# Two-layer hybrid attention model with dense and mixture-of-experts feed-forward layers

A Trainium2 kernel in raw Bass, and a series of changes to it. Each change is traced through the code, then its result is given.

Five engine programs run side by side and are ordered only by semaphores; each producer raises a count and each consumer waits for a running total. Two layers mix 320 tokens in three tiles, with weights streamed by the sync engine into a ring of SBUF slots and matmul results passed through three rings of PSUM banks. The last stage loops over pairs of experts: Pool gathers token rows, the tensor engine forms gate and up products in banks 0 to 3, the scalar engine writes the Silu to hs, the vector engine multiplies into hm, and the tensor engine transposes hm and multiplies it down into banks 6 and 7. The scalar engine copies these banks to ye and stores them in the DRAM rows ybuf, 128 rows per expert block. After all stores, Pool gathers two rows per token through pos into cmb, and the vector engine adds them, weighted by gd, to x.

## The inputs

The reference program's inputs, by name, type and shape:

~~~text
x_prompt: float32 [1, 256, 1024]
x_sample: float32 [1, 64, 1024]
state_gla: float32 [2, 1, 4, 48, 96]
state_conv: float32 [2, 1, 2, 256]
cache_k: float32 [2, 1, 128, 4, 2, 48]
cache_v: float32 [2, 1, 128, 4, 96]
g_mix: float32 [2, 1024]
w_in: float32 [2, 1024, 3088]
w_g2: float32 [2, 16, 192]
b_g2: float32 [2, 192]
g_gla: float32 [2, 96]
w_conv: float32 [2, 3, 256]
g_q: float32 [2, 48]
g_k: float32 [2, 48]
lambda_q1: float32 [2, 48]
lambda_k1: float32 [2, 48]
lambda_q2: float32 [2, 48]
lambda_k2: float32 [2, 48]
g_sub: float32 [2, 96]
w_out: float32 [2, 1024, 1024]
g_ffn: float32 [2, 1024]
ffn_w_gate: float32 [1, 1024, 2816]
ffn_w_up: float32 [1, 1024, 2816]
ffn_w_down: float32 [1, 2816, 1024]
w_router: float32 [1, 1024, 8]
moe_w_gate: float32 [1, 8, 1024, 3584]
moe_w_up: float32 [1, 8, 1024, 3584]
moe_w_down: float32 [1, 8, 3584, 1024]
~~~

## The kernel

This version passes the check below. Parts that the changes do not touch are left out, as marked.

~~~python
from contextlib import ExitStack
import numpy as np
import concourse.bass as bass
from concourse import mybir
F32 = mybir.dt.float32
I32 = mybir.dt.int32
U32 = mybir.dt.uint32
ALU = mybir.AluOpType
ACT = mybir.ActivationFunctionType
AX_X = mybir.AxisListType.X
P = 128
D = 1024
KB = D // P
SEQ, DEC, PAST = 256, 64, 128
T = SEQ + DEC
TILES = [(0, 128), (128, 128), (256, 64)]
NT = len(TILES)
CH = 64
CHUNKS = [(0, 0), (0, 64), (1, 0), (1, 64), (2, 0)]
H = 4
DK = 48
DV = 96
HW = 64
GR = 16
DEPTH = 2
EPS = 1e-6
FF = 2816
FB = FF // P
NE = 8
FE = 3584
FC = FE // 512
FEB = FE // P
MAXB = 3
LAM0 = [0.8 - 0.6 * float(np.exp(-0.3 * l)) for l in range(DEPTH)]
SC = DK ** -0.5
QA, KA, VA, GA, RA = 0, 192, 384, 768, 784
BB, CB, HB = 1168, 1424, 1680
QC, KC, VC = 1936, 2320, 2704
CONST = {}
# ... lines 40 to 44 left out
CONST_W = _at
RING = 4
MRING = 6
SLOT = KB * 512
UNITS = []
# ... lines 50 to 56 left out
UNIT = {u: n for n, u in enumerate(UNITS)}
U0 = len(UNITS)
UE = 3 * FC
MSLOT = [(U0 + _i) % RING for _i in range(RING)] + list(range(RING, MRING))
JOBS_A, JOBS_D, JOBS_S = [], [], []
def _norm_jobs(i):
    for t in range(NT):
        JOBS_A.append(("xt", i, t))
        JOBS_D.append(("xt", i, t))
# ... lines 66 to 95 left out
class PsumRing:
    def __init__(self, banks, jobs, full, free):
        self.banks, self.full, self.free = banks, full, free
        self.n = {j: i for i, j in enumerate(jobs)}
        self.count = len(jobs)
    def bank(self, job):
        return self.banks[self.n[job] % len(self.banks)]
    def begin(self, pe, job):
        n = self.n[job]
        if n >= len(self.banks):
            pe.wait_ge(self.free, n - len(self.banks) + 1)
        return self.bank(job)
    def filled(self, job):
        return self.n[job] + 1
    emptied = filled
class Steps:
    def __init__(self, eng, sem):
        self.eng, self.sem, self.n = eng, sem, 0
    def __call__(self, ins):
        ins.then_inc(self.sem, 1)
        self.n += 1
        self.eng.wait_ge(self.sem, self.n)
def build(nc, A, O):
    (y_p, y_s, k_p, v_p, gla_p, conv_p, k_s, v_s, gla_s, conv_s) = O
    hx = nc.dram_tensor("normed_rows", (T, D), F32, kind="Internal").ap()
    ybuf = nc.dram_tensor("expert_rows", (MAXB * NE * P, D), F32, kind="Internal").ap()
    with ExitStack() as ctx:
        def sb(name, shape, dt=F32, stack=ctx):
            return stack.enter_context(nc.sbuf_tensor(name, shape, dt))
        def sem(name):
            return ctx.enter_context(nc.semaphore(name))
        banks = [ctx.enter_context(nc.psum_tensor(f"bank{i}", [P, 512], F32)) for i in range(8)]
# ... lines 128 to 130 left out
        RA_ = PsumRing(banks[0:3], JOBS_A, A_full, A_free)
        RD_ = PsumRing(banks[3:6], JOBS_D, D_full, D_free)
        RS_ = PsumRing(banks[6:8], JOBS_S, S_full, S_free)
# ... lines 134 to 137 left out
        const = sb("const_sb", [P, CONST_W])
        pcol = sb("pcol", [P, 48])
        bc = sb("bc", [P, 960])
        wga = sb("wga", [P, DEPTH, KB, GR])
        wg2 = sb("wg2", [GR, DEPTH, 2, P])
        wr = sb("wr", [P, KB, NE])
        small_ss = sb("small_ss", [P, 18 * DEPTH, 8])
        small_rs = sb("small_rs", [P, 18 * DEPTH, 8])
        half_neg = sb("half_neg", [P, 8])
        zeros = sb("zeros", [P, D])
        CG = sb("CG", [P, DEPTH, 2, NT, DK])
        SG = sb("SG", [P, DEPTH, 2, NT, DK])
        lamt = sb("lamt", [P, 2, DEPTH])
        neglam = sb("neglam", [P, DEPTH])
        def C(name, rows=P):
            a, w = CONST[name]
            return const[0:rows, a:a + w]
        ident = C("ident")
        cc = C("cc").rearrange("p (t d) -> p t d", t=NT)
        ssn = C("ss").rearrange("p (t d) -> p t d", t=NT)
        def gcol(norm):
            at = (norm % 2) * 16 + (norm // 2) * 8
            return pcol[:, at:at + 8]
        def wconv(l, j, b):
            at = 32 + l * 6 + j * 2 + b
            return pcol[:, at:at + 1]
        def bg2(l, pair):
            return pcol[:, 44 + 2 * l + pair:45 + 2 * l + pair]
# ... lines 166 to 170 left out
        def mb(name, shape, dt=F32):
            return sb(name, shape, dt, mix)
        over = ring[:, RING:MRING, :].rearrange("p s n -> p (s n)")
        taken = [0]
        def ov_(*shape):
            n = int(np.prod(shape))
            a = over[:, taken[0]:taken[0] + n]
            taken[0] += n
            assert taken[0] <= (MRING - RING) * SLOT
            names = " ".join("abc"[:len(shape)])
            return a.rearrange(f"p ({names}) -> p {names}", **dict(zip("abc", shape)))
# ... lines 182 to 213 left out
        S = mb("S", [P, len(CHUNKS) + 1, 2, DV])
# ... lines 215 to 228 left out
        M = sb("M", [P, NT, NE])
# ... lines 230 to 239 left out
        G = sb("G", [P, 2, NT, MAXB * P])
        idx = sb("idx", [P, MAXB * NE + 1], U32)
        idc = sb("idc", [P, 1], U32)
        xg = sb("xg", [P, D])
# ... lines 244 to 249 left out
        const_in, prow_in, brow_in, x_in, w_small = sem("const_in"), sem("prow_in"), sem("brow_in"), sem("x_in"), sem("w_small")
        prow_zero, wg2_zero, pool_zero = sem("prow_zero"), sem("wg2_zero"), sem("pool_zero")
        past_in, hist_in, s0_in = sem("past_in"), sem("hist_in"), sem("s0_in")
        ring_full = [sem(f"ring_full{i}") for i in range(RING)]
        mring_full = [sem(f"mring_full{i}") for i in range(MRING)]
        unit_used = sem("unit_used")
        bcast_ready, tables_ready, lam_exp = sem("bcast_ready"), sem("tables_ready"), sem("lam_exp")
        rows_sq, ss_ready, rs_ready = sem("rows_sq"), sem("ss_ready"), sem("rs_ready")
        xhat_ready = sem("xhat_ready")
        sq_ready = sem("sq_ready")
        ln_ready, d_ready, exps_ready, gk_ready = sem("ln_ready"), sem("d_ready"), sem("exps_ready"), sem("gk_ready")
        rope_ready, att_ready, state_ready, conv_ready = sem("rope_ready"), sem("att_ready"), sem("state_ready"), sem("conv_ready")
        era_ready, ya_ready, yc_ready = sem("era_ready"), sem("ya_ready"), sem("yc_ready")
        nm_ready, am_ready = sem("nm_ready"), sem("am_ready")
        zero_out = sem("zero_out")
        k_out, v_out, st_out, cv_out, y_out = sem("k_out"), sem("v_out"), sem("st_out"), sem("cv_out"), sem("y_out")
        hx_out, gate_in, gate_out, M_ready = sem("hx_out"), sem("gate_in"), sem("gate_out"), sem("M_ready")
        G_ready, G_used, idx_ready, pairs_ready, pos_ready = sem("G_ready"), sem("G_used"), sem("idx_ready"), sem("pairs_ready"), sem("pos_ready")
        idc_ready, xg_in, ye_out, rows_out = sem("idc_ready"), sem("xg_in"), sem("ye_out"), sem("rows_out")
        g_full, g_free, u_full, u_free = sem("g_full"), sem("g_free"), sem("u_full"), sem("u_free")
        t_full, t_free, y_free = sem("t_full"), sem("t_free"), sem("y_free")
        cmb_in, cmb_used = [sem(f"cmb_in{k}") for k in range(2)], sem("cmb_used")
        pe_step, dve_step, act_step, pool_step = sem("pe_step"), sem("dve_step"), sem("act_step"), sem("pool_step")
        NS = 12
        def rs_slot(l, what, t):
            return 18 * l + {"mix": 0, "kc": 3, "qc": 6, "oa": 9, "oc": 12, "ffn": 15}[what] + t
        def ss_count(l, what, t):
            return NS * l + {"kc": 0, "qc": 3, "oa": 6, "oc": 9}[what] + t + 1
        block = ctx.enter_context(nc.Block())
        @block.sync
        def _(sp):
            def cols(w, a, n):
                return w[:, a:a + n].rearrange("(k p) n -> p k n", p=P)
            def source(u):
                kind = u[0]
                if kind in ("g", "u"):
                    w = A["ffn_w_gate" if kind == "g" else "ffn_w_up"]
                    n = min(512, FF - 512 * u[1])
                    return cols(w[0], 512 * u[1], n), (KB, n)
                if kind == "d":
                    n = min(4, FB - 4 * u[1])
                    return A["ffn_w_down"][0, 512 * u[1]:512 * u[1] + P * n, :].rearrange("(b p) n -> p b n", p=P), (n, D)
                if kind == "wo":
                    return A["w_out"][u[1], 512 * u[2]:512 * u[2] + 512, :].rearrange("(b p) n -> p b n", p=P), (4, D)
                a, n = {"qk": (QA, 384), "bc": (BB, 512), "hb": (HB, 256), "kc": (KC, 384), "qc": (QC, 384),
                        "vc": (VC, 384), "va": (VA, 384), "ra": (RA, 384)}[kind]
                return cols(A["w_in"][u[1]], a, n), (KB, n)
            for n, u in enumerate(UNITS):
                src, (b, w) = source(u)
                if n >= RING:
                    sp.wait_ge(unit_used, n - RING + 1)
                sp.dma_start(ring[:, n % RING, 0:b * w].rearrange("p (b n) -> p b n", b=b), src).then_inc(ring_full[n % RING], 16)
            wg_v = A["moe_w_gate"][0].rearrange("e (k p) n -> e p k n", p=P)
            wu_v = A["moe_w_up"][0].rearrange("e (k p) n -> e p k n", p=P)
            wd_v = A["moe_w_down"][0].rearrange("e (c b p) n -> e c p b n", b=4, p=P)
            def pair(e, first):
                for i in range(2 * UE):
                    h, j = divmod(i, UE)
                    s = MSLOT[i % MRING]
                    if i < RING:
                        sp.wait_ge(unit_used, first + (i - RING + 1))
                    else:
                        sp.wait_ge(unit_used, first + max(0, i - MRING + 1))
                    if i == RING:
                        sp.wait_ge(v_out, 16 * 2 * DEPTH)
                        sp.wait_ge(cv_out, 16 * 4 * DEPTH)
                    if j < 2 * FC:
                        w = wg_v if j % 2 == 0 else wu_v
                        src = w[bass.ds(e + h, 1), :, :, 512 * (j // 2):512 * (j // 2) + 512]
                        dst = ring[:, s, :].rearrange("p (k n) -> p k n", k=KB)
                    else:
                        src = wd_v[bass.ds(e + h, 1), j - 2 * FC]
                        dst = ring[:, s, :].rearrange("p (b n) -> p b n", b=4)
                    sp.dma_start(dst, src.rearrange("e p k n -> p (e k) n")).then_inc(mring_full[s], 16)
            with sp.Fori(0, NE // 2) as ip:
                pair(ip * 2, ip * (2 * UE) + U0)
            sp.wait_ge(pairs_ready, 1)
            more = sp.value_load(npair[0:1, 1:2], min_val=0, max_val=NE // 2 * (MAXB - 1))
            with sp.If(more > 0):
                with sp.Fori(0, more) as ip:
                    pair((ip % (NE // 2)) * 2, ip * (2 * UE) + (U0 + NE * UE))
        @block.gpsimd
        def _(pool):
# ... lines 333 to 339 left out
                           A["b_g2"].rearrange("l (r h d) -> (l r) h d", r=2, h=2)).then_inc(prow_in, 16)
            step(nc.gpsimd.memset(wg2[:], 0.0))
            for l in range(DEPTH):
                for r in range(2):
                    pool.dma_start(wg2[:, l, r, :].rearrange("g (h d) -> g h d", d=HW)[:, :, 0:DK],
                                   A["w_g2"][l].rearrange("g (r h d) -> g r h d", r=2, h=2)[:, r]).then_inc(w_small, 16)
                pool.dma_start(wga[:, l], A["w_in"][l, :, GA:GA + GR].rearrange("(k p) n -> p k n", p=P),
                               ).then_inc(w_small, 16)
            pool.dma_start(wr[:], A["w_router"][0].rearrange("(k p) n -> p k n", p=P)).then_inc(w_small, 16)
            for tile in (att[:], S[:], up, pkr[:], zeros[:]):
                nc.gpsimd.memset(tile, 0.0).then_inc(pool_zero, 1)
            nc.gpsimd.memset(half_neg[:], -0.5).then_inc(pool_zero, 1)
            pool.wait_ge(pool_zero, 6)
            def loads(l):
                pool.dma_start(pkr[:, :, 0:DK], A["cache_k"][l, 0].rearrange("t h c d -> t (h c) d")).then_inc(past_in, 16)
                pool.dma_start(pv[:, l, :], A["cache_v"][l, 0].rearrange("t h d -> t (h d)")).then_inc(past_in, 16)
                for h in range(2):
                    pool.dma_start(S[HW * h:HW * h + DK, 5], A["state_gla"][l, 0].rearrange("(r h) d e -> h d r e", h=2)[h]).then_inc(s0_in, 16)
                for b in range(2):
                    with nc.allow_non_contiguous_dma(reason="two columns of history"):
                        pool.dma_start(up[:, b, SEQ + 2:SEQ + 4], A["state_conv"][l, 0, :, b * P:b * P + P].rearrange("j p -> p j")).then_inc(hist_in, 16)
            loads(0)
            pool.wait_ge(const_in, 16)
            pool.wait_ge(bcast_ready, 1)
            hd = DK // 2
            for l in range(DEPTH):
                for w in range(2):
                    g = bq[:, w, l, :]
                    nc.gpsimd.tensor_tensor(CG[:, l, w], cc, g.unsqueeze(1).to_broadcast([P, NT, DK]), ALU.mult)
                    nc.gpsimd.tensor_tensor(SG[:, l, w, :, 0:hd], ssn[:, :, 0:hd], g[:, hd:DK].unsqueeze(1).to_broadcast([P, NT, hd]), ALU.mult)
                    nc.gpsimd.tensor_tensor(SG[:, l, w, :, hd:DK], ssn[:, :, hd:DK], g[:, 0:hd].unsqueeze(1).to_broadcast([P, NT, hd]), ALU.mult)
                last = nc.gpsimd.tensor_scalar(bsub[:, l], bsub[:, l], 1.0 - LAM0[l], None, ALU.mult)
                last.then_inc(tables_ready, 1)
            def rsqrt(slot, rows, n, width):
                v, r = small_ss[0:rows, slot, 0:width], small_rs[0:rows, slot, 0:width]
                step(nc.gpsimd.tensor_scalar(v, v, 1.0 / n, EPS, ALU.mult, ALU.add))
                nc.gpsimd.tensor_tensor(r, v, half_neg[0:rows, 0:width], ALU.pow).then_inc(rs_ready, 1)
            def keys_and_history_out(l):
                for t in range(NT):
                    pool.wait_ge(rope_ready, 6 * l + t + 1)
                    dst = (k_p[l, 0, P * t:P * t + P] if t < 2 else k_s[l, 0]).rearrange("t h c d -> t (h c) d")
                    pool.dma_start(dst, krope[0:TILES[t][1], t, :, 0:DK]).then_inc(k_out, 16)
                pool.wait_ge(D_free, RD_.emptied(("hb", l, 1)))
                for dst, a in ((conv_p, SEQ), (conv_s, T + 2)):
                    for b in range(2):
                        with nc.allow_non_contiguous_dma(reason="two columns of history"):
                            pool.dma_start(dst[l, 0, :, b * P:b * P + P].rearrange("j p -> p j"), up[:, b, a:a + 2]).then_inc(cv_out, 16)
            def states_out(l):
                pool.wait_ge(D_free, RD_.emptied(("U", l, 4)))
                for dst, c in ((gla_p, 3), (gla_s, 4)):
                    for h in range(2):
                        pool.dma_start(dst[l, 0].rearrange("(r h) d e -> h d r e", h=2)[h], S[HW * h:HW * h + DK, c]).then_inc(st_out, 16)
# ... lines 392 to 416 left out
            pool.wait_ge(pairs_ready, 1)
            pairs = pool.value_load(npair[0:1, 0:1], min_val=NE // 2, max_val=NE // 2 * MAXB)
            def gather():
                pool.indirect_dma_start(out=xg[:], out_offset=None, in_=hx[:, :],
                                        in_offset=bass.IndirectOffsetOnAxis(ap=idc[:, 0:1], axis=0)).then_inc(xg_in, 16)
            nc.gpsimd.tensor_copy(idc[:, 0:1], idx[:, 0:1]).then_inc(idc_ready, 1)
            pool.wait_ge(idc_ready, 1)
            with pool.Fori(0, pairs * 2) as n:
                gather()
                pool.wait_ge(t_full, n * 9 + 2)
                pool.wait_ge(xg_in, n * 16 + 16)
                nc.gpsimd.tensor_copy(idc[:, 0:1], idx[:, bass.ds(n + 1, 1)]).then_inc(idc_ready, 1)
                pool.wait_ge(idc_ready, n + 2)
            gather()
            pool.wait_ge(pos_ready, NT)
            pool.wait_ge(rows_out, 1)
            for t, (t0, rows) in enumerate(TILES):
                for k in range(2):
                    if t:
                        pool.wait_ge(cmb_used, 2 * (t - 1) + k + 1)
                    pool.indirect_dma_start(out=cmb[0:rows, k, :], out_offset=None, in_=ybuf[:, :],
                                            in_offset=bass.IndirectOffsetOnAxis(ap=pos[0:rows, t, k:k + 1], axis=0)).then_inc(cmb_in[k], 16)
        @block.scalar
        def _(act):
            step = Steps(act, act_step)
            hs_n = [0]
            act.dma_start(const[:], A["const"]).then_inc(const_in, 16)
            act.dma_start(x[:, 0:2, :], A["x_prompt"][0].rearrange("(t p) d -> p t d", p=P)).then_inc(x_in, 16)
            act.dma_start(x[0:DEC, 2, :], A["x_sample"][0]).then_inc(x_in, 16)
            at = 0
            for name in ("g_q", "g_k", "lambda_q1", "lambda_k1", "lambda_q2", "lambda_k2", "g_gla", "g_sub"):
                n = DEPTH * A[name].shape[1]
                act.dma_start(brow[0:1, at:at + n], A[name].rearrange("l d -> (l d)").unsqueeze(0)).then_inc(brow_in, 16)
                at += n
            def norm_squares(i):
                for t, (t0, rows) in enumerate(TILES):
                    if i == 0:
                        act.wait_ge(x_in, 32)
                    else:
                        job = ("wo", i // 2, t) if i % 2 else ("dn", t)
                        act.wait_ge(A_free, RA_.emptied(job))
                        act.wait_ge(D_free, RD_.emptied(job))
                        if i % 2:
                            act.wait_ge(k_out, 16 * 3 * (i // 2 + 1))
                    nc.scalar.activation(xhat[0:rows, t, :], x[0:rows, t, :], ACT.Square,
                                         accum_out=small_ss[0:rows, rs_slot(i // 2, "ffn" if i % 2 else "mix", t), 0:1]).then_inc(rows_sq, 1)
            def norm_evacuate(i):
                for t, (t0, rows) in enumerate(TILES):
                    act.wait_ge(A_full, RA_.filled(("xt", i, t)))
                    b = RA_.bank(("xt", i, t)).rearrange("p (k n) -> p k n", k=4)
                    for k in range(4):
                        last = nc.scalar.activation(xT[:, k, t0:t0 + rows], b[:, k, 0:rows], ACT.Copy, scale=gcol(i)[:, k:k + 1])
                    last.then_inc(A_free, 1)
# ... lines 470 to 477 left out
            for l in range(DEPTH):
# ... lines 479 to 481 left out
                def copy_a(job, out, in_):
                    act.wait_ge(A_full, RA_.filled(job))
                    nc.scalar.copy(out, in_).then_inc(A_free, 1)
# ... lines 485 to 500 left out
                def squares(src, what, t, rows):
                    n = hs_n[0]
                    hs_n[0] += 1
                    if n >= 2:
                        act.wait_ge(ss_ready, n - 1)
                    nc.scalar.activation(sq[0:rows, n % 2, :], src, ACT.Square).then_inc(sq_ready, 1)
                def squares_of(what):
                    for t, (t0, rows) in enumerate(TILES):
                        act.wait_ge(D_full, RD_.filled((what, l, t)))
                        squares(RD_.bank((what, l, t))[0:rows, 0:384], what, t, rows)
# ... lines 511 to 537 left out
                for n in range(NT * H + 2):
# ... lines 539 to 549 left out
                    if 1 <= n <= NT * H:
# ... lines 551 to 555 left out
                        if t < 2:
                            nc.scalar.copy(aT[:, m % 2, 0:t + 1, :], b[:, 0:t + 1, :]).then_inc(A_free, 1)
                        else:
                            nc.scalar.copy(aT[:, m % 2, 0, 0:rows], b[:, 0, 0:rows])
                            nc.scalar.copy(aT[0:DEC, m % 2, 1, 0:rows], b[0:DEC, 1, 0:rows]).then_inc(A_free, 1)
                    if n in (H + 1, 2 * H + 1, 3 * H + 1):
                        t = n // H - 1
                        rows = TILES[t][1]
                        act.wait_ge(D_full, RD_.filled(("oc", l, t)))
                        squares(RD_.bank(("oc", l, t))[0:rows, 0:384], "oc", t, rows)
                for what, b0 in (("ya", 0), ("yc", 5)):
                    for t, (t0, rows) in enumerate(TILES):
                        copy_a((what, l, t), yT[:, b0:b0 + 3, t0:t0 + rows], RA_.bank((what, l, t)).rearrange("p (k n) -> p k n", k=4)[:, 0:3, 0:rows])
                norm_squares(2 * l + 1)
                norm_evacuate(2 * l + 1)
                if l == 0:
                    act.wait_ge(pool_zero, 6)
                    act.dma_start(ybuf[NE * P:, :].rearrange("(n p) d -> p n d", p=P),
                                  zeros[:].unsqueeze(1).to_broadcast([P, (MAXB - 1) * NE, D])).then_inc(zero_out, 16)
                    for f in range(FB):
                        act.wait_ge(A_full, RA_.filled(("g", f)))
                        if f >= 2:
                            act.wait_ge(D_free, RD_.emptied(("u", f - 2)))
                        nc.scalar.activation(sg[:, f % 2], RA_.bank(("g", f))[:, 0:T], ACT.Silu).then_inc(A_free, 1)
            for t, (t0, rows) in enumerate(TILES):
                act.wait_ge(gate_in, t + 1)
                nc.scalar.activation(gd[0:rows, t, 1:2], gd[0:rows, t, 0:1], ACT.Exp).then_inc(gate_out, 1)
            act.wait_ge(zero_out, 16)
            act.wait_ge(pairs_ready, 1)
            pairs = act.value_load(npair[0:1, 0:1], min_val=NE // 2, max_val=NE // 2 * MAXB)
            tb = [banks[4], banks[5]]
            def xg_halves(base, first):
                for k in range(KB):
                    if k % 4 == 0:
                        act.wait_ge(t_full, base + k // 4 + 1)
                    b = tb[(first + k // 4) % 2]
                    last = nc.scalar.activation(xgT[:, k, :], b[:, 128 * (k % 4):128 * (k % 4) + 128], ACT.Copy, scale=gcol(3)[:, k:k + 1])
                    if k % 4 == 3:
                        last.then_inc(t_free, 1)
            xg_halves(0, 0)
            with act.Fori(0, pairs) as ip:
                for h in range(2):
                    def t_copy(j):
                        n = 2 + 9 * h + j
                        act.wait_ge(t_full, ip * 18 + (n + 1))
                        nc.scalar.copy(hmT[:, 4 * j:4 * j + 4, :].rearrange("p b n -> p (b n)"), tb[n % 2][:]).then_inc(t_free, 1)
                    for j in range(FC):
                        m = FC * h + j
                        act.wait_ge(g_full, ip * (2 * FC) + (m + 1))
                        act.wait_ge(u_free, ip * (2 * FC) + m - 1 if m >= 1 else ip * (2 * FC))
                        nc.scalar.activation(hs[:, m % 2, :], banks[m % 2][:], ACT.Silu).then_inc(g_free, 1)
                        if j:
                            t_copy(j - 1)
                    t_copy(FC - 1)
                    xg_halves(ip * 18 + (9 * h + 9), 9 * h + 9)
                    act.wait_ge(unit_used, ip * (2 * UE) + (U0 + UE * (h + 1)))
                    act.wait_ge(ye_out, ip * 32 + 16 * h)
                    nc.scalar.copy(ye[:, 0:512], banks[6][:])
                    nc.scalar.copy(ye[:, 512:1024], banks[7][:]).then_inc(y_free, 1)
                    act.wait_ge(y_free, ip * 2 + (h + 1))
                    act.dma_start(ybuf[bass.ds(ip * (2 * P) + h * P, P), :], ye[:]).then_inc(ye_out, 16)
            act.wait_ge(ye_out, pairs * 32)
            nc.scalar.copy(hs[0:1, 0, 0:1], ye[0:1, 0:1]).then_inc(rows_out, 1)
            for t in range(NT):
                act.wait_ge(cmb_used, 2 * (t + 1))
                act.dma_start(y_p[0, P * t:P * t + P] if t < 2 else y_s[0], x[0:TILES[t][1], t, :]).then_inc(y_out, 16)
            act.wait_ge(y_out, 16 * NT)
            act.wait_ge(k_out, 16 * NT * DEPTH)
            act.wait_ge(v_out, 16 * 2 * DEPTH)
            act.wait_ge(st_out, 16 * 4 * DEPTH)
            act.wait_ge(cv_out, 16 * 4 * DEPTH)
            act.wait_ge(hx_out, 16 * NT)
        @block.vector
        def _(dve):
            step = Steps(dve, dve_step)
            V = nc.vector
# ... lines 632 to 644 left out
            def norm(i):
# ... lines 646 to 649 left out
                for t, (t0, rows) in enumerate(TILES):
# ... lines 651 to 654 left out
                    V.tensor_tensor(xT[:, 4:8, t0:t0 + rows], RD_.bank(job).rearrange("p (k n) -> p k n", k=4)[:, :, 0:rows],
                                    gcol(i)[:, 4:8].unsqueeze(2).to_broadcast([P, 4, rows]), ALU.mult).then_inc(D_free, 1)
            def sum_squares(l, what, t, rows, groups):
                n = ss_count(l, what, t)
                dve.wait_ge(sq_ready, n)
                V.tensor_reduce(small_ss[0:rows, rs_slot(l, what, t), 0:groups],
                                sq[0:rows, (n - 1) % 2, :].rearrange("p (g d) -> p g d", g=groups), AX_X, ALU.add).then_inc(ss_ready, 1)
            def scaled(l, what, t, rows, groups, out):
                s = rs_slot(l, what, t)
                dve.wait_ge(rs_ready, s + 1)
                V.tensor_tensor(out[0:rows].rearrange("p (g d) -> p g d", g=groups),
                                RD_.bank((what, l, t))[0:rows, 0:384].rearrange("p (g d) -> p g d", g=groups),
                                small_rs[0:rows, s, 0:groups].unsqueeze(2).to_broadcast([rows, groups, 384 // groups]),
                                ALU.mult).then_inc(D_free, 1)
                dve.wait_ge(D_free, RD_.emptied((what, l, t)))
            for l in range(DEPTH):
                norm(2 * l)
                for r in range(2):
                    dve.wait_ge(D_full, RD_.filled(("gl", l, r)))
                    V.tensor_scalar(z[:, r], RD_.bank(("gl", l, r))[:, 0:T], bg2(l, r), None, ALU.add).then_inc(D_free, 1)
                    dve.wait_ge(D_free, RD_.emptied(("gl", l, r)))
                step(V.tensor_scalar(cum, z, 0.0, None, ALU.min))
                for b in range(2):
                    dve.wait_ge(D_full, RD_.filled(("hb", l, b)))
                    dve.wait_ge(A_free, RA_.emptied(("cb", l, b)))
                    if b == 0:
                        dve.wait_ge(pool_zero, 6)
                        dve.wait_ge(hist_in, 32 * (l + 1))
                    hbk = RD_.bank(("hb", l, b))
                    step(V.tensor_tensor(up[:, b, 2:2 + SEQ], hbk[:, 0:SEQ], cbs[:, b, 0:SEQ], ALU.mult))
                    V.tensor_tensor(up[:, b, SEQ + 4:T + 4], hbk[:, SEQ:T], cbs[:, b, SEQ:T], ALU.mult).then_inc(D_free, 1)
                dve.wait_ge(D_free, RD_.emptied(("hb", l, 1)))
                dve.wait_ge(ln_ready, l + 1)
                step(V.tensor_tensor(d1, cum, e1, ALU.subtract))
                for r in range(2):
                    step(V.tensor_tensor_scan(cum[:, r], C("scan"), d1[:, r], 0.0, ALU.mult, ALU.add))
                c5 = cum.rearrange("p r (c n) -> p (r c) n", n=CH)
                V.tensor_tensor(d1.rearrange("p r (c n) -> p (r c) n", n=CH), c5,
                                c5[:, :, CH // 2 - 1:CH // 2].to_broadcast([P, 10, CH]), ALU.subtract).then_inc(d_ready, 1)
                V.tensor_tensor(ed.rearrange("p r (c n) -> p (r c) n", n=CH),
                                c5[:, :, CH - 1:CH].to_broadcast([P, 10, CH]), c5, ALU.subtract).then_inc(d_ready, 1)
                def rope(what, out):
                    w = {"qc": 0, "kc": 1}[what]
# ... lines 698 to 702 left out
                    for t, (t0, rows) in enumerate(TILES):
# ... lines 704 to 707 left out
                        def tab(x_, lo, hi):
                            return x_[0:rows, l, w, t, lo:hi].unsqueeze(1).to_broadcast([rows, 8, hi - lo])
# ... lines 710 to 712 left out
                        V.tensor_tensor(out[0:rows, t, :, 0:DK], a, b, ALU.add).then_inc(rope_ready, 1)
                        dve.wait_ge(rope_ready, 6 * l + (0 if what == "kc" else 3) + t + 1)
                rope("kc", krope)
                dve.wait_ge(exps_ready, l + 1)
# ... lines 717 to 738 left out
                for t, (t0, rows) in enumerate(TILES):
                    dve.wait_ge(D_full, RD_.filled(("att", l, t)))
                    V.copy_predicated(att[0:rows, t].rearrange("p h n -> p (h n)"), msk[0:rows], RD_.bank(("att", l, t))[0:rows, 0:H * CH]).then_inc(D_free, 1)
                ebc = eb.rearrange("p r (c n) -> p r c n", n=CH)
                for c in range(len(CHUNKS)):
                    dve.wait_ge(D_full, RD_.filled(("U", l, c)))
                    U = RD_.bank(("U", l, c))[:, 0:2 * DV].rearrange("p (r d) -> p r d", r=2)
# ... lines 746 to 758 left out
                def head_norm(what, t, rows, gain):
                    scaled(l, what, t, rows, H, t1)
                    return (t1[0:rows].rearrange("p (g d) -> p g d", g=H),
                            gain[0:rows, l].unsqueeze(1).to_broadcast([rows, H, DV]))
# ... lines 763 to 796 left out
                def add_to_x(job):
                    for t, (t0, rows) in enumerate(TILES):
                        for full, free, R, lo in ((A_full, A_free, RA_, 0), (D_full, D_free, RD_, 512)):
                            dve.wait_ge(full, R.filled(job(t)))
                            xs = x[0:rows, t, lo:lo + 512]
                            V.tensor_tensor(xs, xs, R.bank(job(t))[0:rows, :], ALU.add).then_inc(free, 1)
                add_to_x(lambda t: ("wo", l, t))
                norm(2 * l + 1)
# ... lines 805 to 829 left out
            dve.wait_ge(D_full, RD_.filled(("cnt",)))
            V.tensor_reduce(cntm[0:1, 0:1], RD_.bank(("cnt",))[0:1, 0:NE], AX_X, ALU.max).then_inc(D_free, 1)
            dve.wait_ge(D_free, RD_.emptied(("cnt",)))
            for b in range(1, MAXB):
# ... lines 834 to 844 left out
            dve.wait_ge(D_full, RD_.filled(("idx",)))
            V.tensor_copy(idx[:, 0:MAXB * NE], RD_.bank(("idx",))[:, 0:MAXB * NE]).then_inc(idx_ready, 1)
            for t, (t0, rows) in enumerate(TILES):
                for k in range(2):
# ... lines 849 to 851 left out
                step(V.tensor_tensor(posf[0:rows, t], posf[0:rows, t], rk2[0:rows, t], ALU.add))
                for b in range(1, MAXB):
                    step(V.tensor_scalar(ov[0:rows], rk2[0:rows, t], float(P * b), float(NE * P - P), ALU.is_ge, ALU.mult))
                    step(V.tensor_tensor(posf[0:rows, t], posf[0:rows, t], ov[0:rows], ALU.add))
                V.tensor_copy(pos[0:rows, t], posf[0:rows, t]).then_inc(pos_ready, 1)
                dve.wait_ge(gate_out, t + 1)
                step(V.tensor_scalar(gd[0:rows, t, 0:1], gd[0:rows, t, 1:2], 1.0, None, ALU.add))
                step(V.reciprocal(gd[0:rows, t, 2:3], gd[0:rows, t, 0:1]))
                step(V.tensor_tensor(gd[0:rows, t, 3:4], gd[0:rows, t, 1:2], gd[0:rows, t, 2:3], ALU.mult))
            dve.wait_ge(pairs_ready, 1)
            pairs = dve.value_load(npair[0:1, 0:1], min_val=NE // 2, max_val=NE // 2 * MAXB)
            with dve.Fori(0, pairs) as ip:
                for m in range(2 * FC):
                    h, j = divmod(m, FC)
                    dve.wait_ge(u_full, ip * (2 * FC) + (m + 1))
                    dve.wait_ge(g_free, ip * (2 * FC) + (m + 1))
                    if j >= 2:
                        dve.wait_ge(t_full, ip * 18 + (2 + 9 * h + j - 1))
                    else:
                        dve.wait_ge(t_full, ip * 18 + (2 + 9 * h))
                    V.tensor_tensor(hm[:, m % 2, :], hs[:, m % 2, :], banks[2 + m % 2][:], ALU.mult).then_inc(u_free, 1)
            for t, (t0, rows) in enumerate(TILES):
                for k in range(2):
                    dve.wait_ge(cmb_in[k], 16 * (t + 1))
                    xs = x[0:rows, t, :]
                    V.scalar_tensor_tensor(out=xs, in0=cmb[0:rows, k, :], scalar=gd[0:rows, t, 2 + k:3 + k], in1=xs,
                                           op0=ALU.mult, op1=ALU.add).then_inc(cmb_used, 1)
                    dve.wait_ge(cmb_used, 2 * t + k + 1)
        @block.tensor
        def _(pe):
            TE = nc.tensor
            owed = [0]
            step = Steps(pe, pe_step)
            def issue(ins):
                if owed[0]:
                    ins.then_inc(unit_used, 1)
                    owed[0] -= 1
                return ins
            def mm(out, lhsT, rhs, start, stop):
                return issue(TE.matmul(out, lhsT, rhs, start=start, stop=stop))
            def tr(out, in_, rows):
                return issue(TE.transpose(out, in_, ident[0:rows, 0:rows]))
            def unit(u):
                n = UNIT[u]
                pe.wait_ge(ring_full[n % RING], 16 * (n // RING + 1))
                return ring[:, n % RING, :]
            def done():
                assert owed[0] == 0
                owed[0] = 1
# ... lines 901 to 906 left out
            def norm(i):
                for t, (t0, rows) in enumerate(TILES):
                    pe.wait_ge(xhat_ready, 3 * i + t + 1)
                    for R, full, k0 in ((RA_, A_full, 0), (RD_, D_full, 4)):
                        b = R.begin(pe, ("xt", i, t))
                        for k in range(4):
                            last = tr(b[:, 128 * k:128 * k + rows], xhat[0:rows, t, 128 * (k0 + k):128 * (k0 + k) + 128], rows)
                        last.then_inc(full, 1)
            def xT_ready(i):
                pe.wait_ge(A_free, RA_.emptied(("xt", i, 2)))
                pe.wait_ge(D_free, RD_.emptied(("xt", i, 2)))
            for l in range(DEPTH):
# ... lines 919 to 922 left out
                def features(R, full, job, lhs, rows):
                    b = R.begin(pe, job)[0:rows, 0:T]
                    for k in range(KB):
                        last = mm(b, lhs(k), xT[:, k, :], k == 0, k == KB - 1)
                    last.then_inc(full, 1)
                def tokens(R, full, what):
                    w = unit((what, l))
                    for t, (t0, rows) in enumerate(TILES):
                        b = R.begin(pe, (what, l, t))[0:rows, 0:384]
                        for k in range(KB):
                            last = mm(b, xT[:, k, t0:t0 + rows], w[:, 384 * k:384 * k + 384], k == 0, k == KB - 1)
                        last.then_inc(full, 1)
                    done()
                def heads_T(job, t, src):
                    rows = TILES[t][1]
                    b = RA_.begin(pe, job)
                    for h in range(H):
                        last = tr(b[:, 128 * h:128 * h + rows], src[0:rows, 2 * h:2 * h + 2, :].rearrange("p c d -> p (c d)"), rows)
                    last.then_inc(A_full, 1)
# ... lines 942 to 995 left out
                for t, (t0, rows) in enumerate(TILES):
                    b = RD_.begin(pe, ("oa", l, t))
                    if t == 0:
                        pe.wait_ge(D_free, RD_.emptied(("att", l, 2)))
                    pe.wait_ge(D_free, RD_.emptied(("U", l, {0: 0, 1: 2, 2: 4}[t])))
                    work = {0: [], HW: []}
# ... lines 1002 to 1129 left out
            pe.wait_ge(pairs_ready, 1)
            pairs = pe.value_load(npair[0:1, 0:1], min_val=NE // 2, max_val=NE // 2 * MAXB)
            tb = [banks[4], banks[5]]
            def xg_T(first, base):
                for i in range(2):
                    if base is not None:
                        pe.wait_ge(t_free, base + (first + i - 1))
                    for k in range(4):
                        last = tr(tb[(first + i) % 2][:, 128 * k:128 * k + 128], xg[:, 512 * i + 128 * k:512 * i + 128 * k + 128], P)
                    last.then_inc(t_full, 1)
            pe.wait_ge(xg_in, 16)
            xg_T(0, None)
            with pe.Fori(0, pairs) as ip:
                for h in range(2):
                    def slot(i):
                        n = UE * h + i
                        s = MSLOT[n % MRING]
                        pe.wait_ge(mring_full[s], ip * (16 * 2 * UE // MRING) + 16 * (n // MRING + 1))
                        return ring[:, s, :]
                    def h_T(j):
                        m, n = FC * h + j, 2 + 9 * h + j
                        pe.wait_ge(u_free, ip * (2 * FC) + (m + 1))
                        pe.wait_ge(t_free, ip * 18 + (n - 1))
                        for k in range(4):
                            last = tr(tb[n % 2][:, 128 * k:128 * k + 128], hm[:, m % 2, 128 * k:128 * k + 128], P)
                        last.then_inc(t_full, 1)
                    pe.wait_ge(t_free, ip * 18 + (2 + 9 * h))
                    for j in range(FC):
                        m = FC * h + j
                        for i, (full, free) in enumerate(((g_full, g_free), (u_full, u_free))):
                            w = slot(2 * j + i)
                            pe.wait_ge(free, ip * (2 * FC) + m - 1 if m >= 1 else ip * (2 * FC))
                            for k in range(KB):
                                last = mm(banks[2 * i + m % 2][:], xgT[:, k, :], w[:, 512 * k:512 * k + 512], k == 0, k == KB - 1)
                            last.then_inc(full, 1)
                            done()
                        if j:
                            h_T(j - 1)
                    pe.wait_ge(y_free, ip * 2 + h)
                    for j in range(FC):
                        if j == 1:
                            h_T(FC - 1)
                        if j == 3:
                            pe.wait_ge(xg_in, ip * 32 + 16 * (h + 2))
                            xg_T(9 * h + 9, ip * 18)
                        w = slot(2 * FC + j)
                        pe.wait_ge(t_free, ip * 18 + (2 + 9 * h + j + 1))
                        for k in range(4):
                            for i in range(2):
                                last = mm(banks[6 + i][:], hmT[:, 4 * j + k, :], w[:, 1024 * k + 512 * i:1024 * k + 512 * i + 512],
                                          j == 0 and k == 0, j == FC - 1 and k == 3)
                        if j < FC - 1:
                            done()
                        else:
                            last.then_inc(unit_used, 1)
_INS = ['x_prompt', 'x_sample', 'state_gla', 'state_conv', 'cache_k', 'cache_v', 'g_mix', 'w_in', 'w_g2', 'b_g2', 'g_gla',
        'w_conv', 'g_q', 'g_k', 'lambda_q1', 'lambda_k1', 'lambda_q2', 'lambda_k2', 'g_sub', 'w_out', 'g_ffn',
        'ffn_w_gate', 'ffn_w_up', 'ffn_w_down', 'w_router', 'moe_w_gate', 'moe_w_up', 'moe_w_down']
_OUTS = [(1, SEQ, D), (1, DEC, D), (DEPTH, 1, SEQ, H, 2, DK), (DEPTH, 1, SEQ, H, DV), (DEPTH, 1, H, DK, DV), (DEPTH, 1, 2, 256),
         (DEPTH, 1, DEC, H, 2, DK), (DEPTH, 1, DEC, H, DV), (DEPTH, 1, H, DK, DV), (DEPTH, 1, 2, 256)]
def _constants():
    c = np.zeros((P, CONST_W), np.float32)
    def at(name):
        a, w = CONST[name]
        return c[:, a:a + w]
# ... lines 1195 to 1210 left out
    at("attm")[:] = np.tile((p % CH)[:, None] <= np.arange(CH)[None, :], (1, H))
# ... lines 1212 to 1214 left out
def kernel(**inputs):
# ... lines 1216 to 1220 left out
    aps = {name: nc.dram_tensor(name, a.shape, mybir.dt.from_np(a.dtype), kind="ExternalInput").ap() for name, a in arrays.items()}
    outs = [nc.dram_tensor(f"out_{i}", shape, F32, kind="ExternalOutput").ap() for i, shape in enumerate(_OUTS)]
# ... lines 1223 to 1226 left out
~~~

## The check

Each version is built for the chip and then run in the instruction-level simulator with its race detector on. The run must end, and the outputs must be finite and agree with the reference within bounds. A version can fail by a data race (a PSUM bank conflict among them), a semaphore race, a deadlock, NaN or inf, wrong values, a read of memory that it has not written, or a refusal by the build. The simulator fills memory that was never written with NaN and refuses most reads of bytes that still belong to an earlier tile.

## Change 1, to the kernel above

~~~diff
--- before.py
+++ after.py
@@ -261,7 +261,6 @@
         rope_ready, att_ready, state_ready, conv_ready = sem("rope_ready"), sem("att_ready"), sem("state_ready"), sem("conv_ready")
         era_ready, ya_ready, yc_ready = sem("era_ready"), sem("ya_ready"), sem("yc_ready")
         nm_ready, am_ready = sem("nm_ready"), sem("am_ready")
-        zero_out = sem("zero_out")
         k_out, v_out, st_out, cv_out, y_out = sem("k_out"), sem("v_out"), sem("st_out"), sem("cv_out"), sem("y_out")
         hx_out, gate_in, gate_out, M_ready = sem("hx_out"), sem("gate_in"), sem("gate_out"), sem("M_ready")
         G_ready, G_used, idx_ready, pairs_ready, pos_ready = sem("G_ready"), sem("G_used"), sem("idx_ready"), sem("pairs_ready"), sem("pos_ready")
@@ -571,7 +570,7 @@
                 if l == 0:
                     act.wait_ge(pool_zero, 6)
                     act.dma_start(ybuf[NE * P:, :].rearrange("(n p) d -> p n d", p=P),
-                                  zeros[:].unsqueeze(1).to_broadcast([P, (MAXB - 1) * NE, D])).then_inc(zero_out, 16)
+                                  zeros[:].unsqueeze(1).to_broadcast([P, (MAXB - 1) * NE, D])).then_inc(ye_out, 16)
                     for f in range(FB):
                         act.wait_ge(A_full, RA_.filled(("g", f)))
                         if f >= 2:
@@ -580,7 +579,8 @@
             for t, (t0, rows) in enumerate(TILES):
                 act.wait_ge(gate_in, t + 1)
                 nc.scalar.activation(gd[0:rows, t, 1:2], gd[0:rows, t, 0:1], ACT.Exp).then_inc(gate_out, 1)
-            act.wait_ge(zero_out, 16)
+            act.nop().then_inc(g_free, 1)
+            act.nop().then_inc(y_free, 1)
             act.wait_ge(pairs_ready, 1)
             pairs = act.value_load(npair[0:1, 0:1], min_val=NE // 2, max_val=NE // 2 * MAXB)
             tb = [banks[4], banks[5]]
@@ -602,19 +602,19 @@
                     for j in range(FC):
                         m = FC * h + j
                         act.wait_ge(g_full, ip * (2 * FC) + (m + 1))
-                        act.wait_ge(u_free, ip * (2 * FC) + m - 1 if m >= 1 else ip * (2 * FC))
+                        act.wait_ge(u_free, ip * (2 * FC) + max(m, 1))
                         nc.scalar.activation(hs[:, m % 2, :], banks[m % 2][:], ACT.Silu).then_inc(g_free, 1)
                         if j:
                             t_copy(j - 1)
                     t_copy(FC - 1)
                     xg_halves(ip * 18 + (9 * h + 9), 9 * h + 9)
                     act.wait_ge(unit_used, ip * (2 * UE) + (U0 + UE * (h + 1)))
-                    act.wait_ge(ye_out, ip * 32 + 16 * h)
+                    act.wait_ge(ye_out, ip * 32 + 16 * (h + 1))
                     nc.scalar.copy(ye[:, 0:512], banks[6][:])
                     nc.scalar.copy(ye[:, 512:1024], banks[7][:]).then_inc(y_free, 1)
-                    act.wait_ge(y_free, ip * 2 + (h + 1))
+                    act.wait_ge(y_free, ip * 2 + (h + 2))
                     act.dma_start(ybuf[bass.ds(ip * (2 * P) + h * P, P), :], ye[:]).then_inc(ye_out, 16)
-            act.wait_ge(ye_out, pairs * 32)
+            act.wait_ge(ye_out, pairs * 32 + 16)
             nc.scalar.copy(hs[0:1, 0, 0:1], ye[0:1, 0:1]).then_inc(rows_out, 1)
             for t in range(NT):
                 act.wait_ge(cmb_used, 2 * (t + 1))
@@ -858,13 +858,14 @@
                 step(V.tensor_scalar(gd[0:rows, t, 0:1], gd[0:rows, t, 1:2], 1.0, None, ALU.add))
                 step(V.reciprocal(gd[0:rows, t, 2:3], gd[0:rows, t, 0:1]))
                 step(V.tensor_tensor(gd[0:rows, t, 3:4], gd[0:rows, t, 1:2], gd[0:rows, t, 2:3], ALU.mult))
+            dve.nop().then_inc(u_free, 1)
             dve.wait_ge(pairs_ready, 1)
             pairs = dve.value_load(npair[0:1, 0:1], min_val=NE // 2, max_val=NE // 2 * MAXB)
             with dve.Fori(0, pairs) as ip:
                 for m in range(2 * FC):
                     h, j = divmod(m, FC)
                     dve.wait_ge(u_full, ip * (2 * FC) + (m + 1))
-                    dve.wait_ge(g_free, ip * (2 * FC) + (m + 1))
+                    dve.wait_ge(g_free, ip * (2 * FC) + (m + 2))
                     if j >= 2:
                         dve.wait_ge(t_full, ip * 18 + (2 + 9 * h + j - 1))
                     else:
@@ -1148,7 +1149,7 @@
                         return ring[:, s, :]
                     def h_T(j):
                         m, n = FC * h + j, 2 + 9 * h + j
-                        pe.wait_ge(u_free, ip * (2 * FC) + (m + 1))
+                        pe.wait_ge(u_free, ip * (2 * FC) + (m + 2))
                         pe.wait_ge(t_free, ip * 18 + (n - 1))
                         for k in range(4):
                             last = tr(tb[n % 2][:, 128 * k:128 * k + 128], hm[:, m % 2, 128 * k:128 * k + 128], P)
@@ -1158,14 +1159,14 @@
                         m = FC * h + j
                         for i, (full, free) in enumerate(((g_full, g_free), (u_full, u_free))):
                             w = slot(2 * j + i)
-                            pe.wait_ge(free, ip * (2 * FC) + m - 1 if m >= 1 else ip * (2 * FC))
+                            pe.wait_ge(free, ip * (2 * FC) + max(m, 1))
                             for k in range(KB):
                                 last = mm(banks[2 * i + m % 2][:], xgT[:, k, :], w[:, 512 * k:512 * k + 512], k == 0, k == KB - 1)
                             last.then_inc(full, 1)
                             done()
                         if j:
                             h_T(j - 1)
-                    pe.wait_ge(y_free, ip * 2 + h)
+                    pe.wait_ge(y_free, ip * 2 + (h + 1))
                     for j in range(FC):
                         if j == 1:
                             h_T(FC - 1)
~~~

The change drops zero_out, puts the zero fill of ybuf on ye_out, seeds g_free, u_free and y_free with one nop increment each, and moves their waits to match. Two things are to be checked: whether every wait on g_free, u_free and y_free still stands for the same bank, hs, hm or ye event, and whether the zero fill lands before any store of ye to ybuf.

The three nops each run once, before the loops, so g_free, u_free and y_free stand one above the Silus, products and evacuations done. `ip * (2 * FC) + max(m, 1)` less the seed is 14 * ip + m - 1 for m >= 1 and 14 * ip for m = 0, the old numbers for the gate and up banks and for hs. The product's m + 2 less one still includes Silu m, and the m + 2 in `h_T` less one includes product m. On y_free, h + 1 and h + 2 stand for h and h + 1 evacuations. At ip = 0, m = 0 the waits for 1 are met by the seeds, so the loop starts.

The fill adds 16 to ye_out and is issued in layer 0. The first `act.wait_ge(ye_out, ip * 32 + 16 * (h + 1))` asks for 16 while no store of ye has been issued, so those 16 are the fill's alone. The first store follows that wait in the scalar program. Later waits count the fill and every store issued so far, and `pairs * 32 + 16` counts all of them before rows_out.

Verdict: it passes the check.

Result: the version passed the check.

## Change 2, to the kernel above

~~~diff
--- before.py
+++ after.py
@@ -678,7 +678,7 @@
                     dve.wait_ge(D_full, RD_.filled(("hb", l, b)))
                     dve.wait_ge(A_free, RA_.emptied(("cb", l, b)))
                     if b == 0:
-                        dve.wait_ge(pool_zero, 6)
+                        dve.wait_ge(pool_zero, 5)
                         dve.wait_ge(hist_in, 32 * (l + 1))
                     hbk = RD_.bank(("hb", l, b))
                     step(V.tensor_tensor(up[:, b, 2:2 + SEQ], hbk[:, 0:SEQ], cbs[:, b, 0:SEQ], ALU.mult))
~~~

The change lowers the vector engine's wait on pool_zero, before its first write to up, from six increments to five. Two things are to be checked: whether the memset of up and the history loads into it are complete before the vector engine writes up, and whether every other tile counted by pool_zero is set before the vector engine depends on it.

Pool sets att, S, up, pkr, zeros and half_neg, each adding 1 to pool_zero, and stands at `pool.wait_ge(pool_zero, 6)` before `def loads(l)`. In the printed lines only `loads` adds to hist_in, 16 for each of the two loads into `up[:, b, SEQ + 2:SEQ + 4]`. After its lowered wait the vector engine still meets `dve.wait_ge(hist_in, 32 * (l + 1))`, which at l = 0 asks for 32, both loads whole. Those loads are issued only once six increments have been seen, so hist_in at 32 implies that all six memsets, up among them, are complete. Both writes to up follow this wait.

att is filled by `V.copy_predicated` further down the vector program, behind the same hist_in wait, and so is every later vector use of S. The loads into pkr come from Pool after its own wait for six. zeros is read by the scalar engine's fill behind its own `act.wait_ge(pool_zero, 6)`, and half_neg by `rsqrt` on Pool. The vector engine therefore reaches its first write to up no earlier with five than with six.

Verdict: it passes the check.

Result: the version passed the check.

## Change 3, to the kernel above

~~~diff
--- before.py
+++ after.py
@@ -569,9 +569,6 @@
                 norm_squares(2 * l + 1)
                 norm_evacuate(2 * l + 1)
                 if l == 0:
-                    act.wait_ge(pool_zero, 6)
-                    act.dma_start(ybuf[NE * P:, :].rearrange("(n p) d -> p n d", p=P),
-                                  zeros[:].unsqueeze(1).to_broadcast([P, (MAXB - 1) * NE, D])).then_inc(zero_out, 16)
                     for f in range(FB):
                         act.wait_ge(A_full, RA_.filled(("g", f)))
                         if f >= 2:
@@ -580,7 +577,6 @@
             for t, (t0, rows) in enumerate(TILES):
                 act.wait_ge(gate_in, t + 1)
                 nc.scalar.activation(gd[0:rows, t, 1:2], gd[0:rows, t, 0:1], ACT.Exp).then_inc(gate_out, 1)
-            act.wait_ge(zero_out, 16)
             act.wait_ge(pairs_ready, 1)
             pairs = act.value_load(npair[0:1, 0:1], min_val=NE // 2, max_val=NE // 2 * MAXB)
             tb = [banks[4], banks[5]]
~~~

The change removes the DMA that fills the rows of ybuf from NE * P on with zeros, together with both scalar-engine waits that served it. Two things are to be checked: whether every row of ybuf that the gathers through pos read has been stored from ye, and whether nothing else relied on the order that the waits on pool_zero and zero_out gave the scalar engine.

The fill covered rows NE * P = 1024 to 3071. Trip ip stores 128 rows of ye at ip * 256 + h * 128, so the trips leave rows 0 to pairs * 256 - 1 stored without a gap, and rows_out, which the gathers wait for, follows `act.wait_ge(ye_out, pairs * 32)`. A pos outside that range would have fetched zeros and dropped one expert's share of a token, since the weights in gd are 1 / (1 + e) and e / (1 + e) with e from Exp, neither of them zero. The kernel above forms the right sum, so its pos names stored rows only, and the lines that compute pos are unchanged.

zeros was read by the removed DMA alone, and zero_out was raised by it and awaited by one line, also removed. Pool and the vector engine still see six increments of pool_zero. The scalar wait on pool_zero stood in layer 0, after the mixer lines had already run once without it. The wait on zero_out kept the fill ahead of stores from ip = 4 on; without the fill each row has a single writer.

Verdict: it passes the check.

Result: the version passed the check.

## Change 4, on top of change 1

~~~diff
--- before.py
+++ after.py
@@ -602,7 +602,7 @@
                     for j in range(FC):
                         m = FC * h + j
                         act.wait_ge(g_full, ip * (2 * FC) + (m + 1))
-                        act.wait_ge(u_free, ip * (2 * FC) + max(m, 1))
+                        act.wait_ge(u_free, ip * (2 * FC) + m - 1 if m >= 1 else ip * (2 * FC))
                         nc.scalar.activation(hs[:, m % 2, :], banks[m % 2][:], ACT.Silu).then_inc(g_free, 1)
                         if j:
                             t_copy(j - 1)
~~~

The change lowers the scalar engine's wait on u_free before the Silu by one, while the seed in u_free and the other waits stay. Two things are to be checked: whether the product of step m - 2 has read hs[:, m % 2] before the Silu of step m writes it, and whether the same order holds where h or ip advances.

With the seed counted, the lowered wait at step m >= 2 leaves only 14 * ip + m - 2 products certain, those before product m - 2. But for j >= 2 the scalar program has already passed `t_copy(j - 2)`, issued in step j - 1. That copy waits for t_full at n + 1, the transposes of `h_T(j - 2)`. Matmuls complete in program order, as the Trainium skill states on "TensorE: Matmul & The Clock Gate", so the count names exactly those. `h_T(j - 2)` belongs to step m - 2 and waits for u_free at 14 * ip + m, which is the seed and every product through m - 2. So hs[:, m % 2] has been read before the Silu of step m.

At j = 0 and j = 1 of h = 1, steps 7 and 8 reuse the halves last read by products 5 and 6. The scalar engine has by then run `t_copy(FC - 1)` of h = 0, which needs `h_T(6)` and through it product 6. At the next ip, steps 0 and 1 follow `t_copy(FC - 1)` of h = 1, which needs product 13. At ip = 0 steps 0 and 1 have no earlier reader.

Verdict: it passes the check.

Result: the version passed the check.

## Change 5, on top of change 1

~~~diff
--- before.py
+++ after.py
@@ -865,7 +865,7 @@
                 for m in range(2 * FC):
                     h, j = divmod(m, FC)
                     dve.wait_ge(u_full, ip * (2 * FC) + (m + 1))
-                    dve.wait_ge(g_free, ip * (2 * FC) + (m + 2))
+                    dve.wait_ge(g_free, ip * (2 * FC) + (m + 1))
                     if j >= 2:
                         dve.wait_ge(t_full, ip * 18 + (2 + 9 * h + j - 1))
                     else:
~~~

The change lowers the vector engine's wait on g_free in the expert loop from m + 2 to m + 1, with the seed in g_free kept. Two things are to be checked: whether the Silu of step m has written hs[:, m % 2] before the product reads it, and whether the waits on u_full and t_full keep banks[2 + m % 2] filled and hm[:, m % 2] free for that product.

In the version it starts from, `act.nop().then_inc(g_free, 1)` runs before the loop, so g_free equals one plus the Silus done. The lowered wait asks for 14 * ip + m + 1, which is the seed and the Silus before step m. At ip = 0, m = 0 it asks for 1, and the nop alone gives that. Silu 0 writes hs[:, 0] after g_full reaches 1, and raises g_free to 2 when done. Product 0 no longer waits for that second increment.

u_full at m + 1 means that the up matmuls of step m have filled banks[2 + m % 2]. For j >= 2 the t_full wait includes the transposes of `h_T(j - 2)`, which last read hm[:, m % 2]; for j < 2 the number 2 + 9 * h includes every transpose before this h. Both hold, but both are counts of tensor work. At step 0 they are u_full >= 1 and t_full >= 2, and neither the up matmuls of step 0 nor `xg_T(0, None)` waits for Silu 0.

Product 0 therefore reads hs[:, 0] with nothing ordering it after the Silu's write.

Verdict: it fails with a data race.

Result: the version failed with a data race.

~~~text
RaceCondition: Single-core race (core 0)
READ(hs) without proper synchronization with prior op WRITE(hs) which is Activation instruction #309, but this READ is only synchronized with Activation instructions through #308.
Prior Instruction I-1636 : ACT Activation wait:S[u_free]>=R[Activation_tmp_1632] out=[dt.float32@hs_set:[[1024, 128], [1, 512]]] in=[dt.float32@bank0_set:[[512, 128], [1, 512]], 0, 1, 0] func=ActivationFunctionType.Silu  update:S[g_free]++1
Current Instruction I-3005 : DVE TensorTensor wait:S[t_full]>=R[DVE_tmp_3002] out=[dt.float32@hm_set:[[1024, 128], [1, 512]]] in=[dt.float32@hs_set:[[1024, 128], [1, 512]], dt.float32@bank2_set:[[512, 128], [1, 512]]] op=AluOpType.mult  update:S[u_free]++1
~~~
